# A change to a kernel

A Trainium2 kernel in raw Bass. Each change is traced through the code before it is run; then its result is given, and at the end why.

## The inputs

From the reference program:

~~~python
D_MODEL = 2048
BATCH = 1
SEQ = 256
DEPTH = 1
CTX_LEN = 256
GRID_W = 64
N_DIR = 2
MIX_WIDTH = D_MODEL
GLA_HEADS = 4
GLA_WIDTH = MIX_WIDTH // 2
GLA_DV = GLA_WIDTH // GLA_HEADS
GLA_DK = GLA_DV // 2
GLA_LR = 16
GLA_NORMALIZER = 16.0
MLSTM_HEADS = 4
MLSTM_WIDTH = MIX_WIDTH - GLA_WIDTH
MLSTM_DV = MLSTM_WIDTH // MLSTM_HEADS
MLSTM_DK = MLSTM_DV // 2
CHUNK = 64
D_FF = 128 * ((8 * D_MODEL // 3 + 127) // 128)
CONV_K = 3
EPS = 1e-6
PROJ_SIZES = (GLA_HEADS * GLA_DK, GLA_HEADS * GLA_DK, GLA_WIDTH, GLA_WIDTH, GLA_LR,
              MLSTM_HEADS * MLSTM_DK, MLSTM_HEADS * MLSTM_DK, MLSTM_WIDTH, MLSTM_WIDTH,
              N_DIR * 2 * MLSTM_HEADS)
PROJ_WIDTH = sum(PROJ_SIZES)
PROJ_SPLITS = tuple(int(s) for s in np.cumsum(PROJ_SIZES)[:-1])
DEPTH_2 = 2
PLE_DIM = 256
POOL_EXPAND = 2
E_POOL = POOL_EXPAND * D_MODEL
POOL_WINDOWS = (2, 4, 8, 16)
N_POOL_GROUPS = len(POOL_WINDOWS)
G_POOL = E_POOL // N_POOL_GROUPS
N_HEADS = D_MODEL // 128
V_DIM = 128
def setup_inputs(seed=0):
    out = dict(first_inputs(seed))
    for name, value in second_inputs(seed + 1).items():
        if name != "x":
            out[name + "_2"] = value
    return out
def setup_inputs(seed=0):
    import zlib
    import numpy as np
    out = dict(_drawn_inputs(seed))
    spreads = {}
    factors = {'mlstm_g_norm': 3.092,
     'conv_b': 8.0,
     'post_norm_2': 2.855,
     'pool_scale_2': 3.519,
     'mla_q_norm_2': 6.518,
     'mla_kv_norm_2': 4.033,
     'ple_norm_2': 23.098}
    for name, (base, spread) in spreads.items():
        noise = np.random.default_rng([zlib.crc32(name.encode()), seed]).standard_normal(out[name].shape)
        drawn = base * np.exp(spread * noise) if base else spread * noise
        out[name] = __import__('jax').numpy.asarray(drawn.astype(out[name].dtype))
    for name, factor in factors.items():
        out[name] = (out[name] * factor).astype(out[name].dtype)
    return out
~~~

## The kernel

This version passes the check below. Parts that the changes do not touch are left out, as marked.

~~~python
from contextlib import ExitStack
import numpy as np
import concourse.bass as bass
from concourse import mybir
F32 = mybir.dt.float32
F32R = mybir.dt.float32r
I32 = mybir.dt.int32
I8 = mybir.dt.int8
ALU = mybir.AluOpType
ACT = mybir.ActivationFunctionType
AX = mybir.AxisListType.X
P = 128
D = 2048
KD = D // P
T = 256
HEADS = 4
DK, DV = 128, 256
FF = 5504
KF = FF // P
EPS = 1e-6
NEG = -1e30
GRID_W = 64
GRID_H = T // GRID_W
WINDOWS = (2, 4, 8, 16)
NH = 16
SM_SCALE = (128 + 64) ** -0.5
# ... lines 27 to 63 left out
BASE, COUNT, EVAC = {}, {}, {}
_s, _e = len(FRONT), 0
for _n, _c, _v in PHASES:
    BASE[_n], COUNT[_n], EVAC[_n] = _s, _c, _e
# ... lines 68 to 95 left out
SHARED = {
    "sum": [(n, 1) for n in ("n1", "n2", "np", "nf", "post0", "ple0", "m", "q", "kv", "post1", "ple1")],
    "root": [(n, 1) for n in ("n1", "n2", "np", "nf", "post0", "ple0", "m", "q", "kv", "post1", "ple1")],
    "ssq": [(n, 1) for n in ("np", "ple0", "ple1")],
    "part": [(n, 4) for n in ("ple0", "ple1")],
# ... lines 101 to 106 stand in the diff
def reached(kind, name, n=0):
    names = [a for a, _ in SHARED[kind]]
    return sum(c for _, c in SHARED[kind][:names.index(name)]) + n
class Steps:
    def __init__(self, eng, sem, base=0):
        self.eng, self.sem, self.base, self.n = eng, sem, base, 0
# ... lines 113 to 120 left out
def turns(eng, n, tail=0, lead=0):
# ... lines 122 to 132 left out
def build(nc, A, out):
    with ExitStack() as ctx:
        sems = {}
        def sem(name):
            if name not in sems:
                sems[name] = ctx.enter_context(nc.semaphore(name))
            return sems[name]
# ... lines 140 to 147 left out
        mods = at("mods", 192, 67.5)
        eye = at("eye", P, 68.25)
        ones = at("ones", P, 68.75)
        ssq = at("ssq", T, 69.25)
        rs = at("rs", T, 70.25)
# ... lines 153 to 155 left out
        wk = lambda name, cols, kb, dt=F32, rows=P: at(name, cols, W0 + kb, dt, rows)
# ... lines 157 to 196 left out
        em = [wk("em0", T, 44), wk("em1", T, 45)]
# ... lines 198 to 200 left out
        msq = [wk("msq0", 2 * T, 96), wk("msq1", 2 * T, 98)]
# ... lines 202 to 220 stand in the diff
        up = [wk("up0", UPW, 128), wk("up1", UPW, 129.0625)]
        ws = [wk("ws0", UPW, 130.125), wk("ws1", UPW, 131.1875)]
        pf = wk("pf", T, 132.25)
        gt = [wk("gt0", 2 * T, 128), wk("gt1", 2 * T, 130)]
        O = wk("O", KD * T, 0)
# ... lines 226 to 229 left out
        sgt = [wk("sgt0", T, 54), wk("sgt1", T, 55)]
        nsq = [wk("nsq0", T, 86), wk("nsq1", T, 87)]
        psq = [wk("psq0", T, 88), wk("psq1", T, 89)]
# ... lines 233 to 239 stand in the diff
        cs = wk("cs", 2 * T, 28)
        sg2 = wk("sg2", 16 * T, 32)
# ... lines 242 to 254 left out
        pt = [wk("pt0", 384, 55.5), wk("pt1", 384, 57)]
# ... lines 256 to 265 stand in the diff
        PS = [ctx.enter_context(nc.psum_tensor(f"ps{i}", [P, 512], F32)) for i in range(8)]
        raw_loaded = [sem(f"raw_loaded{i}") for i in range(RING)]
        hi_ready, lo_ready = sem("hi_ready"), sem("lo_ready")
        halves_used = sem("halves_used")
        evacuated = sem("evacuated")
        def v(name, j=0, n=1):
            return vec[:, bass.ds(VEC[name] + j, n)] if not isinstance(j, int) else \
                vec[:, VEC[name] + j:VEC[name] + j + n]
        def blk(t, j, n=1):
            return t[:, bass.ds(j * T, n * T)] if not isinstance(j, int) else t[:, j * T:(j + n) * T]
# ... lines 276 to 286 left out
        def where(phase, i, r):
            return BASE[phase] + RING * i + r
# ... lines 289 to 322 left out
            sp.wait_ge(sem("gate1_used"), 1 + KD)
# ... lines 324 to 326 left out
        def _(act):
# ... lines 328 to 345 left out
            def root(name, dst, src, n, eps=v("eps")):
                act.wait_ge(sem("norm_sum"), reached("sum", name, 1))
                act.activation(dst, src, ACT.Sqrt, bias=eps, scale=1.0 / n).then_inc(sem("norm_root"), 1)
# ... lines 349 to 476 left out
                act.activation(neg_g[:, n * 512:(n + 1) * 512], PS[(7, 2, 0, 1)[n]][:, :], ACT.Copy).then_inc(sem("rep_ready"), 1)
            act.wait_ge(sem("rep_ready"), 4)
# ... lines 479 to 497 left out
            def y_hi(q):
                act.wait_ge(sem("operand_made"), reached("made", "y", q + 1))
                act.activation(blk(yh, 4 * q, 4), y_quad(q), ACT.Copy).then_inc(sem("operand_hi"), 1)
# ... lines 501 to 507 stand in the diff
                act.activation(blk(yg, 2 * h, 2), PS[h][:, :], ACT.Copy).then_inc(sem("gla_evac"), 1)
                act.activation(blk(osq, 2 * h, 2), PS[h][:, :], ACT.Square).then_inc(sem("gla_evac"), 1)
            act.dma_start(R[:, :], A["xt"][:, 0:KD * T]).then_inc(sem("R_loaded"), 16)
# ... lines 511 to 538 left out
            def ff_silu(j, b):
                act.wait_ge(sem("conv"), 9 * j + 9)
                act.activation(sil[b][:, :], acc[b][:, :], ACT.Silu, bias=v("conv_b", j)).then_inc(sem("ff_silu"), 1)
# ... lines 542 to 547 stand in the diff
                first = isinstance(i, int) and i == 0 and r < 2
                if r % 2 == 0:
                    if first:
# ... lines 551 to 565 stand in the diff
                act.activation(blk(xph, o), blk(R, o), ACT.Copy, scale=gp[:, o:o + 1]).then_inc(sem("operand_hi"), 1)
# ... lines 567 to 570 left out
                act.activation(psq[o % 2][:, :], blk(R, o), ACT.Square, scale=v("gfin", o)).then_inc(sem("down_sq"), 1)
# ... lines 572 to 578 left out
            for o in range(KD - 4, KD):
# ... lines 580 to 595 stand in the diff
                s = 4 * i + r
# ... lines 597 to 608 stand in the diff
            def after_block(tag, pj, squares, hi):
                proj(tag, pj, 0)
# ... lines 611 to 614 left out
            def gate(tag, tail=0):
                name = f"plegate{tag}"
# ... lines 617 to 622 stand in the diff
                        gated_hi(u - 1)
                if tag == 0:
                    gated_hi(KD - 1)
# ... lines 626 to 628 left out
            act.wait_ge(halves_used, 2 * (BASE["pool_out"]))
            p_operand(0, ptr0, pth0)
            for i, r in turns(act, 32):
# ... lines 632 to 638 stand in the diff
            act.dma_start(post[:, :], A["pos"]).then_inc(sem("pos_loaded"), 16)
            root("m", rs[:, :], PS[2][:, 0:T], D)
# ... lines 641 to 654 stand in the diff
                if s == 5:
                    act.wait_ge(sem("q_rot"), 1)
                for b in range(2):
                    dst = blk(qn, 4 * s + 2 * b, 2) if s < 4 else blk(qraw, 2 * b, 2)
# ... lines 659 to 675 left out
            for n in range(NH + 3):
                for k in g_slots_ended(n):
                    split("mla_g", k // 4, k % 4)
                if n < NH:
# ... lines 680 to 682 left out
                    for t, c in ((0, slice(0, P)), (1, slice(P, 3 * P))):
                        act.activation(p_[n % 3][:, c], s_[n % 2][:, c], ACT.Exp, bias=stat[:, 8 * n + t:8 * n + t + 1],
                                       scale=SM_SCALE, accum_out=stat[:, 8 * n + 2 + t:8 * n + 3 + t]).then_inc(sem("p_exp"), 1)
# ... lines 686 to 695 left out
                if n >= 3:
                    h = n - 3
                    act.wait_ge(sem("o_made"), h + 1)
                    act.activation(blk(y3h, h), yt[h % 2][:, :], ACT.Copy).then_inc(sem("y3_hi"), 1)
            p_operand(1, ptr1, pth1)
# ... lines 701 to 707 stand in the diff
        def _(dve):
# ... lines 709 to 964 left out
            dve.wait_ge(sem("rep_ready"), 4)
# ... lines 966 to 984 left out
            def gated_y(y, gain, first_gate, q, bank):
# ... lines 986 to 990 left out
# ... lines 991 to 997 stand in the diff
# ... lines 998 to 1054 left out
            for i, r in turns(dve, 16):
# ... lines 1056 to 1063 stand in the diff
            normed("n2", R, lambda b: amod[:, 2 * KD + b:2 * KD + b + 1], tn, x2h, x2l,
                   shift=lambda b: mview[:, 48 + b, 0:1])
# ... lines 1066 to 1076 stand in the diff
            TAPS = ((accb, 0), (acc, 1), (accb, 2), (acc, 3), (accb, 6), (acc, 5), (accb, 8), (acc, 7))
# ... lines 1078 to 1083 stand in the diff
                        dve.tensor_tensor(acc[b][:, :], acc[b][:, :], accb[b][:, :], ALU.add).then_inc(sem("conv"), 1)
# ... lines 1085 to 1092 left out
            for i, r in turns(dve, 2 * KF, lead=1):
                split("up", i, r)
                j, b = 2 * i + r // 2, r // 2
                first = isinstance(i, int) and i == 0 and r < 2
# ... lines 1097 to 1105 stand in the diff
                    if not first:
# ... lines 1107 to 1114 left out
            dve.tensor_tensor(gp[:, :], v("gfin", 0, KD), v("pre0", 0, KD), ALU.mult).then_inc(sem("gp_ready"), 1)
# ... lines 1116 to 1128 left out
            for s in range(4 * DOWN_SLOTS):
                split("down", s // RING, s % RING)
                q, k = s // DOWN_SLOTS, s % DOWN_SLOTS
                if q and k < 4:
                    down_rest(4 * (q - 1) + k)
# ... lines 1134 to 1144 stand in the diff
                down_sums(o)
            dve.wait_ge(sem("down_sum"), 2 * KD)
            dve.scalar_tensor_tensor(ssqn[:, :], ssq[:, :], EPS, ssqn[:, :], ALU.mult, ALU.add).then_inc(sem("ssq_ready"), 1)
# ... lines 1148 to 1150 left out
            for g in range(4):
                with dve.Fori(4 * g, 4 * g + 4) as i:
# ... lines 1153 to 1171 stand in the diff
                            dst, lag = ws[l % 2], 1 << l
                            st.done(dve.tensor_tensor(dst[:, 16:UPW], src[:, 16:UPW], src[:, 16 - lag:UPW - lag], ALU.add))
# ... lines 1174 to 1180 left out
            for i, r in turns(dve, 16):
# ... lines 1182 to 1184 left out
                dve.wait_ge(sem("y2_x"), s)
# ... lines 1186 to 1189 left out
                ins.then_inc(evacuated, 1)
                dve.wait_ge(sem("y2_hi"), s + 1)
# ... lines 1192 to 1199 stand in the diff
                for q in range(5):
# ... lines 1201 to 1210 left out
            def gated(tag, pj, tail=0):
                dve.memset(ssq[:, :], 0.0).then_inc(sem(f"gate{tag}_used"), 1)
# ... lines 1213 to 1220 stand in the diff
                        accumulate(Steps(dve, sem("square_steps"), reached("steps", "m") + 2 * u), blk(R, u), tmpg)
# ... lines 1222 to 1225 left out
                for i, r in turns(dve, 16, tail, lead=1):
                    split(f"plegate{tag}", i, r)
                    u = 4 * i + r
# ... lines 1229 to 1235 stand in the diff
                        next_rest(u - 2)
# ... lines 1237 to 1239 left out
                    next_rest(KD - 1)
# ... lines 1241 to 1249 stand in the diff
            own.done(dve.tensor_copy(ang[2][:, :], post[:, :]))
# ... lines 1251 to 1268 left out
            def rotate(d1, d2, x1, x2, signal=None):
# ... lines 1270 to 1276 left out
                ins.then_inc(sem(signal), 1) if signal else own.done(ins)
# ... lines 1278 to 1285 stand in the diff
                    accumulate(Steps(dve, sem("square_steps"), reached("steps", "q") + 2 * j), blk(ql, j), rt[3], ssq if j < 4 else ssqk)
# ... lines 1287 to 1345 left out
            p_rest(1, ptr1, pth1, ptl1)
# ... lines 1347 to 1352 stand in the diff
            gated(1, pj1, tail=4)
        @block.tensor
        def _(pe):
            def mm3(o, wh, wl, ah, al, start, stop, swap=False):
                kw = dict(skip_group_check=True)
                if swap:
                    pe.matmul(o, ah, wh, start=start, stop=False, **kw)
                    pe.matmul(o, ah, wl, start=False, stop=False, **kw)
                    return pe.matmul(o, al, wh, start=False, stop=stop, **kw)
# ... lines 1362 to 1367 stand in the diff
                for n in range(min(count, used)):
                    if n % (count // 2) == 0:
                        pe.wait_ge(lo_ready, 2 * s + n // (count // 2) + 1)
                    c = slice(n * SLOT // count, (n + 1) * SLOT // count)
                    ins = product(n, HI[p][:, c], LO[p][:, c])
# ... lines 1373 to 1392 stand in the diff
                src = ssq[:, :] if src is None else src
                o = PS[2][:, 0:T] if o is None else o
                pe.matmul(o, ones[:, :], src, start=True, stop=True, skip_group_check=True).then_inc(sem("norm_sum"), 1)
# ... lines 1396 to 1401 left out
                ins.then_inc(sem("norm_sum"), 1)
# ... lines 1403 to 1412 left out
                def product(n, h, l):
                    lo = (4 * (u % 4) + n) * MW + 2 * (3 - g)
                    c = cwin[:, lo:lo + 16]
                    pe.matmul(PS[6 + r % 2][0:16, :], c, h, start=u == MODS[r][0] and n == 0, stop=False, skip_group_check=True)
                    return pe.matmul(PS[6 + r % 2][0:16, :], c, l, start=False, stop=u == MODS[r][-1] and n == 3, skip_group_check=True)
# ... lines 1418 to 1519 left out
            ins.then_inc(sem("norm_sum"), 1)
# ... lines 1521 to 1549 left out
                    def product(n, h, l):
                        for tt in range(4):
                            kk, s = 4 * (k % 4) + n, tt // 2
                            c = slice((s * KD + kk) * T + (tt % 2) * P, (s * KD + kk) * T + (tt % 2 + 1) * P)
                            ins = mm3(PS[tt][:, :], h, l, xh[:, c], xl[:, c], kk == 0, kk == 15, swap=True)
                        return ins
# ... lines 1556 to 1608 left out
            pe.wait_ge(sem("rep_ready"), 4)
# ... lines 1610 to 1621 left out
            def ml_step(n):
# ... lines 1623 to 1626 left out
# ... lines 1627 to 1633 stand in the diff
                        pe.matmul(PS[4 + d][:, a * T:(a + 1) * T], V[:, vc:vc + P], W[:, t * T:(t + 1) * T], start=t == 0, stop=t == 3,
                                  skip_group_check=True)
# ... lines 1636 to 1672 left out
            group_sums(PS[2][:, 0:T], msq, "ml_sum")
# ... lines 1674 to 1685 stand in the diff
                if q >= 2 and j == 0:
                    pe.wait_ge(evacuated, EVAC["down"] + 4 * (q - 1))
                def product(n, h, l):
# ... lines 1689 to 1717 stand in the diff
                pe.wait_ge(evacuated, EVAC["group"] + u - 1)
# ... lines 1719 to 1738 stand in the diff
            add_squares("post0", ot, PS[2][:, 0:T], 1)
# ... lines 1740 to 1746 stand in the diff
# ... lines 1747 to 1757 left out
            for s in range(4):
                pe.wait_ge(evacuated, EVAC["uv"] + s - 1)
                def product(n, h, l):
                    for t in range(2):
                        c = slice((4 + n) * T + t * P, (4 + n) * T + (t + 1) * P)
                        ins = mm3(PS[2 * (s % 2) + t][:, :], h, l, lath[:, c], latl[:, c], n == 0, n == 3, swap=True)
                    return ins
# ... lines 1765 to 1767 left out
            for n in range(NH + 3):
# ... lines 1769 to 1801 left out
                if n >= 3:
# ... lines 1803 to 1810 left out
                    pe.matmul(o[:, P:T], vb, w[:, 2 * P:3 * P], start=False, stop=True,
                              skip_group_check=True).then_inc(sem("pv_done"), 1)
# ... lines 1813 to 1824 stand in the diff
# ... lines 1825 to 1840 left out
    A = {}
# ... lines 1842 to 1925 left out
~~~

## The check

Each version is built for the chip and then run in the instruction-level simulator with its race detector on. The run must end, and the outputs must be finite and agree with the reference within bounds. A version can fail by a data race, a semaphore race, a deadlock, NaN or inf, wrong values, a read of memory that it has not written, or a refusal by the build. The simulator fills memory that was never written with NaN and refuses most reads of bytes that still belong to an earlier tile.

## Change 1, to the kernel above

~~~diff
--- before.py
+++ after.py
@@ -101,6 +101,8 @@
     "squares": [("n1", 8), ("post0", 8), ("ple0", 4), ("ple1", 4)],
     "steps": [("n2", 32), ("m", 32), ("q", 8), ("kv", 8), ("post1", 32)],
 }
+SHARED["right"] = [("mix", 16), ("up", KF), ("down", 16), ("pool_in", 64), ("mla_in", 14), ("mla_out", 16), ("ple1", 16)]
+SHARED["whole"] = [("up", KF), ("pool_in", 64), ("mla_in", 14), ("ple1", 16)]
 SHARED["made"] = [("x1", 8), ("y", 4), ("n2", 4), ("lat", 2)]
 for _k in ("hi", "x"):
     SHARED[_k] = [("x1", 8), ("y", 4), ("n2", 4), ("np", 16), ("ple0", 4), ("m", 16), ("lat", 2), ("ple1", 4)]
@@ -202,19 +204,23 @@
         rgla = wk("rgla", T, 130)
         rml = [wk("rml0", T, 131), wk("rml1", T, 132)]
         onew = wk("onew", 7 * 32, 133)
-        yh, yl = wk("yh", 16 * T, 64, F32R), wk("yl", 16 * T, 80, F32R)
+        y = wk("y", 32 * T, 64, F32R)
+        yh, yl = y[:, 0:16 * T], y[:, 16 * T:32 * T]
         R = wk("R", KD * T, 134)
         tmpx = wk("tmpx", T, 118)
         tn = wk("tn", KD * T, 118)
-        x2h, x2l = wk("x2h", KD * T, 86, F32R), wk("x2l", KD * T, 102, F32R)
-        hh, hl = wk("hh", KF * T, 0, F32R), wk("hl", KF * T, 43, F32R)
+        x2 = wk("x2", 2 * KD * T, 86, F32R)
+        x2h, x2l = x2[:, 0:KD * T], x2[:, KD * T:2 * KD * T]
+        hx = wk("hx", 2 * KF * T, 0, F32R)
+        hh, hl = hx[:, 0:KF * T], hx[:, KF * T:2 * KF * T]
         pad = [wk("pad0", 6 * 66, 118), wk("pad1", 6 * 66, 120)]
         acc = [wk("acc0", T, 122), wk("acc1", T, 123)]
         accb = [wk("accb0", T, 128), wk("accb1", T, 129)]
         sil = [wk("sil0", T, 124), wk("sil1", T, 125)]
         ht = [wk("ht0", T, 126), wk("ht1", T, 127)]
         UPW = 16 + T
-        xph, xpl = wk("xph", KD * T, 96, F32R), wk("xpl", KD * T, 112, F32R)
+        xp = wk("xp", 2 * KD * T, 96, F32R)
+        xph, xpl = xp[:, 0:KD * T], xp[:, KD * T:2 * KD * T]
         ph, pl = wk("ph", 32 * T, 0, F32R), wk("pl", 32 * T, 32, F32R)
         sg = wk("sg", 32 * T, 64)
         y2h, y2l = wk("y2h", 32 * T, 64, F32R), wk("y2l", 32 * T, 96, F32R)
@@ -233,7 +239,8 @@
         ssqn, rs1 = wk("ssqn", T, 90), at("rs1", T, 69.25)
         gp, eps2 = wk("gp", KD, 92), wk("eps2", 1, 92.5)
         rsq = wk("rsq", T, 14.5)
-        xmh, xml = wk("xmh", KD * T, 96, F32R), wk("xml", KD * T, 112, F32R)
+        xm = wk("xm", 2 * KD * T, 96, F32R)
+        xmh, xml = xm[:, 0:KD * T], xm[:, KD * T:2 * KD * T]
         ql = wk("ql", 8 * T, 16)
         kpr = wk("kpr", 2 * T, 24)
         kp = wk("kp", 2 * T, 26)
@@ -256,10 +263,12 @@
         maska = wk("maska", 384, 132)
         yt = [wk("yt0", T, 59), wk("yt1", T, 60)]
         stat = wk("stat", 16 * 8, 61)
-        y3h, y3l = wk("y3h", 16 * T, 64, F32R), wk("y3l", 16 * T, 80, F32R)
+        y3 = wk("y3", 32 * T, 64, F32R)
+        y3h, y3l = y3[:, 0:16 * T], y3[:, 16 * T:32 * T]
         pj1 = wk("pj1", KD * T, 16)
         ot1 = wk("ot1", KD * T, 32)
-        fxh, fxl = wk("fxh", KD * T, 96, F32R), wk("fxl", KD * T, 112, F32R)
+        fx = wk("fx", 2 * KD * T, 96, F32R)
+        fxh, fxl = fx[:, 0:KD * T], fx[:, KD * T:2 * KD * T]
         pth1, ptl1, ptr1 = wk("pth1", 2 * T, 128, F32R), wk("ptl1", 2 * T, 130, F32R), wk("ptr1", 2 * T, 132)
         post = wk("post", T, 86, I32)
         ang = [wk(f"ang{i}", T, 87 + i) for i in range(4)]
@@ -501,7 +510,7 @@
             weights(0)
             for p in range(2):
                 act.wait_ge(sem("row_rep"), 5 + p)
-                act.activation(em[p][:, :], PS[4 + p][:, 0:T], ACT.Copy).then_inc(sem("em_ready"), 1)
+                act.activation(em[p][:, :], PS[4 + p][:, 0:T], ACT.Copy).then_inc(sem("rep_ready"), 1)
             weights(1)
             for h in range(HEADS):
                 act.wait_ge(sem("gla_out"), h + 1)
@@ -542,6 +551,13 @@
             def ff_hi(j, b):
                 act.wait_ge(sem("ff_made"), j + 1)
                 act.activation(blk(hh, j), ht[b][:, :], ACT.Copy).then_inc(sem("ff_hi"), 1)
+            def ff_value(j, b):
+                act.wait_ge(halves_used, 2 * (BASE["up"] + 2 * j + 2))
+                if not isinstance(j, int) or j >= 2:
+                    act.wait_ge(sem("ff_x"), j - 1)
+                act.activation(ht[b][:, :], PS[2 * b + 1][:, T:2 * T], ACT.Copy).then_inc(sem("value_right"), 1)
+            def inside(b):
+                return pad[b][:, :].rearrange("p (y x) -> p y x", x=66)[:, 1:1 + GRID_H, 1:1 + GRID_W]
             for i, r in turns(act, 2 * KF, lead=1):
                 split("up", i, r)
                 j, b = 2 * i + r // 2, r // 2
@@ -551,15 +567,18 @@
                         act.wait_ge(sem("pads_zeroed"), 1)
                     else:
                         ff_silu(j - 1, 1 - b)
+                        ff_value(j - 1, 1 - b)
                     act.wait_ge(halves_used, 2 * (where("up", i, r) + 1))
                     if not isinstance(i, int) or i:
                         act.wait_ge(sem("ff_silu"), j - 1)
-                    act.activation(pad[b][:, :].rearrange("p (y x) -> p y x", x=66)[:, 1:1 + GRID_H, 1:1 + GRID_W],
-                                   PS[r][:, 0:T].rearrange("p (y x) -> p y x", x=GRID_W), ACT.Copy).then_inc(sem("pad_ready"), 1)
-                    act.activation(acc[b][:, :], PS[r][:, 0:T], ACT.Copy, scale=v("conv_w", 9 * j + 4)).then_inc(sem("gate_used"), 1)
+                    act.activation(inside(b), PS[r][:, T:2 * T].rearrange("p (y x) -> p y x", x=GRID_W), ACT.Copy).then_inc(sem("right"), 1)
+                    act.wait_ge(sem("pad_made"), j + 1)
+                    act.activation(acc[b][:, :].rearrange("p (y x) -> p y x", x=GRID_W), inside(b), ACT.Copy,
+                                   scale=v("conv_w", 9 * j + 4)).then_inc(sem("gate_used"), 1)
                 elif not first:
                     ff_hi(j - 1, 1 - b)
             ff_silu(KF - 1, 0)
+            ff_value(KF - 1, 0)
             ff_hi(KF - 1, 0)
             def down_hi(o):
                 act.wait_ge(evacuated, EVAC["down"] + o + 1)
@@ -580,16 +599,18 @@
                 down_hi(o)
             for o in range(KD - 4, KD):
                 down_squares(o)
-            root("np", rs[:, :], PS[5][:, 0:T], D, eps2[:, :])
-            root("nf", rs1[:, :], PS[4][:, 0:T], D)
+            root("np", rs[:, :], PS[1][:, 0:T], D, eps2[:, :])
+            root("nf", rs1[:, :], PS[0][:, 0:T], D)
             with act.Fori(0, 16) as i:
                 for r in range(4):
                     split("pool_in", i, r)
                     u = 2 * i + r // 2
+                    act.wait_ge(halves_used, 2 * (where("pool_in", i, r) + 1))
+                    act.activation(blk(sg, u) if r % 2 else up[r // 2][:, 16:UPW], PS[4 + r][:, T:2 * T], ACT.Copy).then_inc(sem("right"), 1)
                     if r % 2:
+                        act.wait_ge(evacuated, EVAC["pool_in"] + (4 * i + (r + 1)))
                         act.wait_ge(sem("pool_made"), u + 1)
                         act.activation(blk(ph, u), pf[:, :], ACT.Copy).then_inc(sem("pool_hi"), 1)
-                        act.wait_ge(evacuated, EVAC["pool_in"] + (4 * i + (r + 1)))
                         act.activation(blk(sg, u), blk(sg, u), ACT.Silu).then_inc(sem("sg_ready"), 1)
             for i, r in turns(act, 16):
                 split("group", i, r)
@@ -597,12 +618,14 @@
                 act.wait_ge(evacuated, EVAC["group"] + s + 1)
                 act.activation(blk(y2h, 2 * s, 2), gt[r % 2][:, :], ACT.Copy).then_inc(sem("y2_hi"), 1)
             def p_operand(tag, ptr, pth):
-                act.dma_start(ptr[:, :], A["pt"][:, tag * 2 * T:(tag + 1) * 2 * T]).then_inc(sem(f"p{tag}_loaded"), 16)
-                act.wait_ge(sem(f"p{tag}_loaded"), 16)
-                act.activation(pth[:, :], ptr[:, :], ACT.Copy).then_inc(sem(f"p{tag}_hi"), 1)
+                act.dma_start(ptr[:, :], A["pt"][:, tag * 2 * T:(tag + 1) * 2 * T]).then_inc(sem("p_loaded"), 16)
+                act.wait_ge(sem("p_loaded"), 16 * (tag + 1))
+                act.activation(pth[:, :], ptr[:, :], ACT.Copy).then_inc(sem("p_hi"), 1)
             def proj(tag, pj, s):
                 split(f"proj{tag}", 0, s)
                 act.wait_ge(halves_used, 2 * (BASE[f"proj{tag}"] + s + 1))
+                if tag and not s:
+                    act.wait_ge(evacuated, EVAC["proj1"])
                 for b in range(4):
                     ins = act.activation(blk(pj, 8 * s + 2 * b, 2), PS[4 + b][:, :], ACT.Copy)
                 ins.then_inc(evacuated, 1)
@@ -617,6 +640,11 @@
                 for i, r in turns(act, 16, tail, lead=1):
                     u = 4 * i + r
                     split(name, i, r)
+                    if tag:
+                        act.wait_ge(halves_used, 2 * (where(name, i, r) + 1))
+                        if not isinstance(u, int) or u >= 2:
+                            act.wait_ge(sem("gate1_used"), u)
+                        act.activation(sgt[r % 2][:, :], PS[r % 2][:, T:2 * T], ACT.Copy).then_inc(sem("right"), 1)
                     act.wait_ge(evacuated, EVAC[name] + u + 1)
                     act.activation(sgt[r % 2][:, :], sgt[r % 2][:, :], ACT.Sigmoid).then_inc(sem(f"gate{tag}_ready"), 1)
                     if tag == 0 and (not isinstance(u, int) or u):
@@ -632,7 +660,7 @@
                 split("pool_out", i, r)
             for b in range(8):
                 act.wait_ge(sem("O_copied"), b + 1)
-                c = 2 * ((b + 4) % 8)
+                c = 2 * (7 - (b + 4) % 8)
                 act.activation(blk(ot, c, 2), blk(O, c, 2), ACT.Square).then_inc(sem("squares_ready"), 1)
             after_block(0, pj0, ot, gxh)
             gate(0)
@@ -641,14 +669,21 @@
             act.wait_ge(sem("ang_ready"), 1)
             act.activation(cs[:, T:2 * T], ang[0][:, :], ACT.Sin).then_inc(sem("rope_cs"), 1)
             act.activation(cs[:, 0:T], ang[1][:, :], ACT.Sin, bias=v("halfpi"), scale=-1.0).then_inc(sem("rope_cs"), 1)
+            def mla_right(j):
+                dst = blk(ql, j) if j < 8 else blk(kpr, j - 8) if j < 10 else blk(sg2, j - 10)
+                act.wait_ge(halves_used, 2 * (BASE["mla_in"] + j + 1))
+                act.activation(dst, PS[j % 2][:, T:2 * T], ACT.Copy).then_inc(sem("right"), 1)
             def gates_silu(first, count):
                 act.activation(blk(sg2, first, count), blk(sg2, first, count), ACT.Silu).then_inc(sem("sg2_ready"), 1)
             for j in range(14):
                 split("mla_in", j // 4, j % 4)
                 if j == 10:
+                    mla_right(j)
                     root("q", rsq[:, :], PS[2][:, 0:T], 512)
                     root("kv", rsk[:, :], PS[3][:, 0:T], 512)
                     round_hi("lat", lath, ql, 2)
+                else:
+                    mla_right(j)
             for s in range(6):
                 split("uq", s // 4, s % 4)
                 act.wait_ge(halves_used, 2 * (BASE["uq"] + s + 1))
@@ -701,7 +736,7 @@
             for i, r in turns(act, 16):
                 split("mla_out", i, r)
                 act.wait_ge(halves_used, 2 * (where("mla_out", i, r) + 1))
-                act.activation(blk(O, 4 * i + r), PS[r % 2][:, 0:T], ACT.Copy).then_inc(evacuated, 1)
+                act.activation(blk(O, 4 * i + r), PS[r % 2][:, T:2 * T], ACT.Copy).then_inc(sem("right"), 1)
             after_block(1, pj1, ot1, fxh)
             gate(1, tail=4)
         @block.vector
@@ -991,7 +1026,7 @@
                 dve.tensor_tensor(blk(y, 4 * q, 4), blk(y, 4 * q, 4), blk(gates, first_gate + 4 * q, 4), ALU.mult).then_inc(sem("operand_made"), 1)
             def denominators(p):
                 dve.wait_ge(sem("ml_done"), 4 * p + 4)
-                dve.wait_ge(sem("em_ready"), 2)
+                dve.wait_ge(sem("rep_ready"), 6)
                 den, r = PS[6][:, 0:T], rden[p][:, :]
                 own.done(dve.tensor_tensor(r, den, em[p][:, :], ALU.max))
                 own.wait()
@@ -1056,8 +1091,10 @@
                 split("mix_out", i, r)
                 u = 4 * i + r
                 dve.wait_ge(halves_used, 2 * (where("mix_out", i, r) + 1))
-                dve.scalar_tensor_tensor(blk(R, u), PS[r % 2][:, 0:T], mods[:, bass.ds(64 + 2 * u, 1)], blk(R, u),
-                                         ALU.mult, ALU.add).then_inc(evacuated, 1)
+                gate = mods[:, bass.ds(64 + 2 * u, 1)]
+                dve.scalar_tensor_tensor(blk(R, u), PS[r % 2][:, T:2 * T], gate, blk(R, u), ALU.mult, ALU.add).then_inc(sem("right"), 1)
+                dve.wait_ge(sem("right"), u + 1)
+                dve.scalar_tensor_tensor(blk(R, u), PS[r % 2][:, 0:T], gate, blk(R, u), ALU.mult, ALU.add).then_inc(evacuated, 1)
                 dve.wait_ge(evacuated, EVAC["mix_out"] + u + 1)
                 accumulate(Steps(dve, sem("square_steps"), reached("steps", "n2") + 2 * u), blk(R, u), tmpx)
             recip("n2", rs[:, :])
@@ -1066,11 +1103,11 @@
             own.done(dve.memset(pad[0][:, :], 0.0))
             dve.memset(pad[1][:, :], 0.0).then_inc(sem("pads_zeroed"), 1)
             def ff_product(j, b):
+                dve.wait_ge(sem("value_right"), j + 1)
+                dve.tensor_tensor(ht[b][:, :], ht[b][:, :], PS[2 * b + 1][:, 0:T], ALU.add).then_inc(sem("whole"), 1)
                 dve.wait_ge(sem("ff_silu"), j + 1)
-                dve.wait_ge(halves_used, 2 * (BASE["up"] + 2 * j + 2))
-                if not isinstance(j, int) or j >= 2:
-                    dve.wait_ge(sem("ff_x"), j - 1)
-                dve.tensor_tensor(ht[b][:, :], sil[b][:, :], PS[2 * b + 1][:, 0:T], ALU.mult).then_inc(sem("ff_made"), 1)
+                dve.wait_ge(sem("whole"), reached("whole", "up", 1) + j)
+                dve.tensor_tensor(ht[b][:, :], ht[b][:, :], sil[b][:, :], ALU.mult).then_inc(sem("ff_made"), 1)
             def ff_rest(j, b):
                 dve.wait_ge(sem("ff_hi"), j + 1)
                 dve.tensor_tensor(blk(hl, j), ht[b][:, :], blk(hh, j).bitcast(F32), ALU.subtract).then_inc(sem("ff_x"), 1)
@@ -1078,6 +1115,8 @@
             def conv(j, b, steps):
                 pv = pad[b][:, :].rearrange("p (y x) -> p y x", x=66)
                 for n in steps:
+                    if n == 1:
+                        dve.wait_ge(sem("gate_used"), j + 1)
                     if n >= 2:
                         dve.wait_ge(sem("conv"), 9 * j + (n if n == 8 else n - 1))
                     if n == 8:
@@ -1097,9 +1136,12 @@
                 if r % 2 == 0:
                     if not first:
                         ff_product(j - 1, 1 - b)
-                    dve.wait_ge(sem("gate_used"), j + 1)
+                    dve.wait_ge(sem("right"), reached("right", "up", 1) + j)
                     if not isinstance(j, int) or j >= 2:
                         dve.wait_ge(sem("conv"), 9 * j - 9)
+                    whole = pad[b][:, :].rearrange("p (y x) -> p y x", x=66)[:, 1:1 + GRID_H, 1:1 + GRID_W]
+                    dve.tensor_tensor(whole, whole, PS[r][:, 0:T].rearrange("p (y x) -> p y x", x=GRID_W), ALU.add).then_inc(sem("pad_made"), 1)
+                    dve.wait_ge(sem("pad_made"), j + 1)
                     conv(j, b, range(5))
                 else:
                     conv(j, b, range(5, 9))
@@ -1134,11 +1176,13 @@
                     down_sums(4 * (q - 1) + k)
                 if k == DOWN_SLOTS - 1:
                     dve.wait_ge(halves_used, 2 * (BASE["down"] + s + 1))
-                    for a in range(4):
-                        o = 4 * q + a
-                        c = slice((a % 2) * T, (a % 2 + 1) * T)
-                        dve.scalar_tensor_tensor(blk(R, o), PS[4 + 2 * (q % 2) + a // 2][:, c], mods[:, 160 + 2 * o:161 + 2 * o],
-                                                 blk(R, o), ALU.mult, ALU.add).then_inc(evacuated, 1)
+                    for c, signal in ((slice(T, 2 * T), sem("right")), (slice(0, T), evacuated)):
+                        for a in range(4):
+                            o = 4 * q + a
+                            if signal is evacuated:
+                                dve.wait_ge(sem("right"), reached("right", "down", o + 1))
+                            dve.scalar_tensor_tensor(blk(R, o), PS[4 - 4 * (q % 2) + a][:, c], mods[:, 160 + 2 * o:161 + 2 * o],
+                                                     blk(R, o), ALU.mult, ALU.add).then_inc(signal, 1)
             for o in range(KD - 4, KD):
                 down_rest(o)
             for o in range(KD - 4, KD):
@@ -1153,19 +1197,21 @@
                     for r in range(4):
                         split("pool_in", i, r)
                         u = 2 * i + r // 2
-                        if r == 3:
-                            dve.scalar_tensor_tensor(blk(R, i), blk(R, i), v("gfin", i), rs1[:, :], ALU.mult, ALU.mult)
                         if r % 2:
-                            dve.wait_ge(halves_used, 2 * (where("pool_in", i, r) + 1))
-                            dve.tensor_tensor(blk(sg, u), PS[r][:, 0:T], rs[:, :], ALU.mult).then_inc(evacuated, 1)
+                            dve.wait_ge(sem("right"), 4 * i + (reached("right", "pool_in", 1) + r))
+                            dve.tensor_tensor(blk(sg, u), blk(sg, u), PS[4 + r][:, 0:T], ALU.add).then_inc(sem("whole"), 1)
+                            dve.wait_ge(sem("whole"), 4 * i + (reached("whole", "pool_in", 1) + r))
+                            dve.tensor_tensor(blk(sg, u), blk(sg, u), rs[:, :], ALU.mult).then_inc(evacuated, 1)
                             dve.wait_ge(sem("pool_hi"), u + 1)
                             dve.tensor_tensor(blk(pl, u), pf[:, :], blk(ph, u).bitcast(F32), ALU.subtract).then_inc(sem("pool_x"), 1)
                             continue
                         buf = up[r // 2]
                         st = Steps(dve, sem("window_steps"), 8 * sum(range(2, g + 2)) + (g + 2) * (u - 8 * g))
-                        dve.wait_ge(halves_used, 2 * (where("pool_in", i, r) + 1))
+                        dve.wait_ge(sem("right"), 4 * i + (reached("right", "pool_in", 1) + r))
+                        dve.tensor_tensor(buf[:, 16:UPW], buf[:, 16:UPW], PS[4 + r][:, 0:T], ALU.add).then_inc(sem("whole"), 1)
+                        dve.wait_ge(sem("whole"), 4 * i + (reached("whole", "pool_in", 1) + r))
                         dve.wait_ge(sem("pool_x"), u)
-                        dve.tensor_tensor(buf[:, 16:UPW], PS[r][:, 0:T], rs[:, :], ALU.mult).then_inc(evacuated, 1)
+                        dve.tensor_tensor(buf[:, 16:UPW], buf[:, 16:UPW], rs[:, :], ALU.mult).then_inc(evacuated, 1)
                         dve.wait_ge(evacuated, EVAC["pool_in"] + (4 * i + (r + 1)))
                         src = buf
                         for l in range(g + 1):
@@ -1192,8 +1238,8 @@
                 dve.tensor_tensor(blk(y2l, 2 * s, 2), gt[r % 2][:, :], blk(y2h, 2 * s, 2).bitcast(F32),
                                   ALU.subtract).then_inc(sem("y2_x"), 1)
             def p_rest(tag, ptr, pth, ptl):
-                dve.wait_ge(sem(f"p{tag}_hi"), 1)
-                dve.tensor_tensor(ptl[:, :], ptr[:, :], pth[:, :].bitcast(F32), ALU.subtract).then_inc(sem(f"p{tag}_x"), 1)
+                dve.wait_ge(sem("p_hi"), tag + 1)
+                dve.tensor_tensor(ptl[:, :], ptr[:, :], pth[:, :].bitcast(F32), ALU.subtract).then_inc(sem("p_x"), 1)
             def after_block(tag, squares, xh_, xl_):
                 split(f"proj{tag}", 0, 0)
                 recip(f"post{tag}", rs[:, :])
@@ -1213,8 +1259,8 @@
                 dve.wait_ge(sem(f"gate{tag}_used"), 1)
                 def finish(u, b):
                     dve.wait_ge(sem(f"gate{tag}_ready"), u + 1)
-                    dve.tensor_tensor(sgt[b][:, :], sgt[b][:, :], blk(pj, u), ALU.mult).then_inc(sem(f"gate{tag}_mult"), 1)
-                    dve.wait_ge(sem(f"gate{tag}_mult"), u + 1)
+                    dve.tensor_tensor(sgt[b][:, :], sgt[b][:, :], blk(pj, u), ALU.mult).then_inc(sem("gate_mult"), 1)
+                    dve.wait_ge(sem("gate_mult"), u + (KD * tag + 1))
                     dve.tensor_tensor(blk(R, u), blk(R, u), sgt[b][:, :], ALU.add).then_inc(sem(f"gate{tag}_used"), 1)
                     if tag == 0:
                         dve.wait_ge(sem(f"gate{tag}_used"), u + 2)
@@ -1229,7 +1275,13 @@
                     dve.wait_ge(halves_used, 2 * (where(f"plegate{tag}", i, r) + 1))
                     if not isinstance(u, int) or u >= 2:
                         dve.wait_ge(sem(f"gate{tag}_used"), u)
-                    dve.tensor_tensor(sgt[r % 2][:, :], PS[r % 2][:, 0:T], rs[:, :], ALU.mult).then_inc(evacuated, 1)
+                    if tag:
+                        dve.wait_ge(sem("right"), reached("right", "ple1", 1) + u)
+                        dve.tensor_tensor(sgt[r % 2][:, :], sgt[r % 2][:, :], PS[r % 2][:, 0:T], ALU.add).then_inc(sem("whole"), 1)
+                        dve.wait_ge(sem("whole"), reached("whole", "ple1", 1) + u)
+                        dve.tensor_tensor(sgt[r % 2][:, :], sgt[r % 2][:, :], rs[:, :], ALU.mult).then_inc(evacuated, 1)
+                    else:
+                        dve.tensor_tensor(sgt[r % 2][:, :], PS[r % 2][:, 0:T], rs[:, :], ALU.mult).then_inc(evacuated, 1)
                     if not isinstance(u, int) or u >= 1:
                         finish(u - 1, (r + 1) % 2)
                     if tag == 0 and (not isinstance(u, int) or u >= 2):
@@ -1241,9 +1293,12 @@
             p_rest(0, ptr0, pth0, ptl0)
             for i, r in turns(dve, 32):
                 split("pool_out", i, r)
+                if r % 2:
+                    b = 2 * i + r // 2
+                    dve.scalar_tensor_tensor(blk(R, b), blk(R, b), v("gfin", b), rs1[:, :], ALU.mult, ALU.mult)
             dve.wait_ge(halves_used, 2 * (BASE["pool_out"] + 32))
             for b in (4, 5, 6, 7, 0, 1, 2, 3):
-                dve.tensor_copy(blk(O, 2 * b, 2), PS[b][:, :]).then_inc(sem("O_copied"), 1)
+                dve.tensor_copy(blk(O, 2 * (7 - b), 2), PS[b][:, :]).then_inc(sem("O_copied"), 1)
             after_block(0, ot, gxh, gxl)
             gated(0, pj0)
             dve.wait_ge(sem("pos_loaded"), 16)
@@ -1278,8 +1333,10 @@
             for j in range(14):
                 split("mla_in", j // 4, j % 4)
                 dst = blk(ql, j) if j < 8 else blk(kpr, j - 8) if j < 10 else blk(sg2, j - 10)
-                dve.wait_ge(halves_used, 2 * (BASE["mla_in"] + j + 1))
-                dve.tensor_tensor(dst, PS[j % 2][:, 0:T], rs[:, :], ALU.mult).then_inc(evacuated, 1)
+                dve.wait_ge(sem("right"), reached("right", "mla_in", j + 1))
+                dve.tensor_tensor(dst, dst, PS[j % 2][:, 0:T], ALU.add).then_inc(sem("whole"), 1)
+                dve.wait_ge(sem("whole"), reached("whole", "mla_in", j + 1))
+                dve.tensor_tensor(dst, dst, rs[:, :], ALU.mult).then_inc(evacuated, 1)
                 if j < 10:
                     dve.wait_ge(evacuated, EVAC["mla_in"] + j + 1)
                 if j < 8:
@@ -1347,6 +1404,8 @@
             for i, r in turns(dve, 16):
                 split("mla_out", i, r)
                 u = 4 * i + r
+                dve.wait_ge(sem("right"), reached("right", "mla_out", 1) + u)
+                dve.tensor_tensor(blk(O, u), blk(O, u), PS[r % 2][:, 0:T], ALU.add).then_inc(evacuated, 1)
                 dve.wait_ge(evacuated, EVAC["mla_out"] + u + 1)
                 accumulate(Steps(dve, sem("square_steps"), reached("steps", "post1") + 2 * u), blk(O, u), tmpq)
             after_block(1, ot1, fxh, fxl)
@@ -1362,6 +1421,11 @@
                 pe.matmul(o, wh, ah, start=start, stop=False, **kw)
                 pe.matmul(o, wh, al, start=False, stop=False, **kw)
                 return pe.matmul(o, wl, ah, start=False, stop=stop, **kw)
+            def mm2(bank, h, l, pair, k, start, stop):
+                kw = dict(skip_group_check=True)
+                o = PS[bank][:, :].rearrange("p (s t) -> p s t", s=2)
+                pe.matmul(o, h, pair[:, :, k, :], start=start, stop=False, **kw)
+                return pe.matmul(o[:, 0, :], l, pair[:, 0, k, :], start=False, stop=stop, **kw)
             def slot(phase, i, r, product, count=BLOCKS, used=BLOCKS):
                 s = where(phase, i, r)
                 p = (BASE[phase] + r) % PAIR
@@ -1373,20 +1437,24 @@
                     if n == count // 2 - 1:
                         ins.then_inc(halves_used, 1)
                 ins.then_inc(halves_used, 1)
-            def out_block(phase, i, r, ah, al, bank, operand=None):
+            def halves_of(t, n):
+                return t[:, :].rearrange("p (s k t) -> p s k t", s=2, k=n)
+            def out_block(phase, i, r, ah, al, bank, operand=None, pair=None):
                 def product(n, h, l):
                     if operand and isinstance(i, int) and i + r == 0:
                         if operand in ("m", "np"):
                             pe.wait_ge(sem("operand_rest"), reached("x", operand, n + 1))
                         elif n % 4 == 0:
                             pe.wait_ge(sem("operand_rest"), reached("x", operand, n // 4 + 1))
+                    if pair is not None:
+                        return mm2(bank, h, l, pair, n, n == 0, n == 15)
                     return mm3(PS[bank][:, 0:T], h, l, blk(ah, n), blk(al, n), n == 0, n == 15)
                 slot(phase, i, r, product)
-            def out_major(phase, i, r, ah, al, operand=None):
+            def out_major(phase, i, r, ah, al, operand=None, pair=None):
                 u = 4 * i + r
                 if not isinstance(u, int) or EVAC[phase] + u - 1 > 0:
                     pe.wait_ge(evacuated, EVAC[phase] + u - 1)
-                out_block(phase, i, r, ah, al, r % 2, operand)
+                out_block(phase, i, r, ah, al, r % 2, operand, pair)
             def sum_squares(name, kind, o=None, src=None):
                 done = dict(SHARED[kind])[name]
                 pe.wait_ge(sem({"steps": "square_steps", "ssq": "ssq_ready"}[kind]), reached(kind, name, done))
@@ -1627,7 +1695,7 @@
                 if n >= 2:
                     pe.wait_ge(sem("num_evac"), n - 1)
                 else:
-                    pe.wait_ge(sem("em_ready"), n + 1)
+                    pe.wait_ge(sem("rep_ready"), 5 + n)
                 for a in range(2):
                     for t in range(4):
                         vc = t * 2048 + 1024 + h * DV + a * P
@@ -1674,12 +1742,12 @@
             pe.wait_ge(sem("rml_ready"), 2)
             group_rep(3, (0, 1), rml[1], "norm_rep")
             for i, r in turns(pe, 16, lead=1):
-                out_major("mix_out", i, r, yh, yl, "y")
+                out_major("mix_out", i, r, yh, yl, "y", halves_of(y, KD))
             sum_squares("n2", "steps")
             for i, r in turns(pe, 2 * KF, lead=1):
                 if not isinstance(i, int) or i:
-                    pe.wait_ge(sem("ff_made" if r % 2 else "gate_used"), 2 * i + (r // 2 - 1))
-                out_block("up", i, r, x2h, x2l, r, "n2")
+                    pe.wait_ge(sem("ff_made" if r % 2 else "pad_made"), 2 * i + (r // 2 - 1))
+                out_block("up", i, r, x2h, x2l, r, "n2", halves_of(x2, KD))
             for s in range(4 * DOWN_SLOTS):
                 q, j = s // DOWN_SLOTS, 4 * (s % DOWN_SLOTS)
                 units = min(4, KF - j)
@@ -1689,29 +1757,33 @@
                     k, a = j + n // 4, n % 4
                     if q == 0 and a == 0 and k in (0, KF - 2, KF - 1):
                         pe.wait_ge(sem("ff_x"), max(k, KF - 3) + 1)
-                    return mm3(PS[4 + 2 * (q % 2) + a // 2][:, (a % 2) * T:(a % 2 + 1) * T], h, l, blk(hh, k), blk(hl, k),
-                               k == 0 and a % 2 == 0, False)
+                    return mm2(4 - 4 * (q % 2) + a, h, l, halves_of(hx, KF), k, k == 0, False)
                 slot("down", s // RING, s % RING, product, used=4 * units)
-            def k_major(phase, ah, al):
+            def k_major(phase, ah, al, last_operand):
                 def one(i, r, u, first=False):
-                    return slot(phase, i, r, lambda n, h, l: mm3(
-                        PS[n // 2][:, (n % 2) * T:(n % 2 + 1) * T], h, l, blk(ah, u), blk(al, u), first and n % 2 == 0, False))
+                    def product(n, h, l):
+                        if first and n == 12:
+                            pe.wait_ge(evacuated, EVAC["group"] + 16)
+                        return mm3(PS[7 - n // 2][:, (n % 2) * T:(n % 2 + 1) * T], h, l, blk(ah, u), blk(al, u), first and n % 2 == 0, False)
+                    return slot(phase, i, r, product)
                 for r in range(4):
                     one(0, r, r, first=r == 0)
+                last_operand()
                 n = COUNT[phase] // 4
                 with pe.Fori(1, n) as i:
                     for r in range(4):
                         one(i, r, 4 * i + r)
                 for u in range(4 * n, COUNT[phase]):
                     one(n, u % 4, u)
+            pe.wait_ge(evacuated, EVAC["down"] + 12)
             for i, r in turns(pe, 64, lead=1):
                 if not isinstance(i, int) or i:
                     pe.wait_ge(evacuated, EVAC["pool_in"] + (4 * i + (r - 3)))
-                out_block("pool_in", i, r, xph, xpl, r, "np")
+                out_block("pool_in", i, r, xph, xpl, 4 + r, "np", halves_of(xp, KD))
                 if isinstance(i, int) and i + r == 0:
                     pe.wait_ge(sem("ssq_ready"), reached("ssq", "np", 1))
-                    pe.matmul(PS[5][:, 0:T], ones[:, :], ssqn[:, :], start=True, stop=True, skip_group_check=True).then_inc(sem("norm_sum"), 1)
-                    pe.matmul(PS[4][:, 0:T], ones[:, :], ssq[:, :], start=True, stop=True, skip_group_check=True).then_inc(sem("norm_sum"), 1)
+                    pe.matmul(PS[1][:, 0:T], ones[:, :], ssqn[:, :], start=True, stop=True, skip_group_check=True).then_inc(sem("norm_sum"), 1)
+                    pe.matmul(PS[0][:, 0:T], ones[:, :], ssq[:, :], start=True, stop=True, skip_group_check=True).then_inc(sem("norm_sum"), 1)
             for i, r in turns(pe, 16):
                 u = 4 * i + r
                 pe.wait_ge(sem("pool_x"), 8 * i + 8)
@@ -1719,20 +1791,20 @@
                 slot("group", i, r, lambda n, h, l: mm3(
                     PS[r % 2][:, (n // 8) * T:(n // 8 + 1) * T], h, l, blk(ph, 8 * i + n % 8), blk(pl, 8 * i + n % 8),
                     n % 8 == 0, n % 8 == 7))
-            pe.wait_ge(sem("y2_x"), 16)
-            k_major("pool_out", y2h, y2l)
+            pe.wait_ge(sem("y2_x"), 15)
+            k_major("pool_out", y2h, y2l, lambda: pe.wait_ge(sem("y2_x"), 16))
             def proj(tag, pth, ptl, s):
                 if s:
                     pe.wait_ge(evacuated, EVAC[f"proj{tag}"] + 1)
                 slot(f"proj{tag}", 0, s, lambda n, h, l: mm3(
                     PS[4 + n // 4][:, (n // 2 % 2) * T:(n // 2 % 2 + 1) * T], h, l, blk(pth, n % 2), blk(ptl, n % 2),
                     n % 2 == 0, n % 2 == 1))
-            def gate(tag, gh, gl, tail=0):
+            def gate(tag, gh, gl, tail=0, pair=None):
                 for i, r in turns(pe, 16, tail, lead=1):
-                    out_major(f"plegate{tag}", i, r, gh, gl, f"ple{tag}")
+                    out_major(f"plegate{tag}", i, r, gh, gl, f"ple{tag}", pair)
                     if isinstance(i, int) and i + r == 0:
                         sum_squares(f"ple{tag}", "ssq")
-            pe.wait_ge(sem("p0_x"), 1)
+            pe.wait_ge(sem("p_x"), 1)
             pe.wait_ge(sem("O_copied"), 4)
             proj(0, pth0, ptl0, 0)
             pe.wait_ge(sem("O_copied"), 8)
@@ -1740,7 +1812,7 @@
             proj(0, pth0, ptl0, 1)
             gate(0, gxh, gxl)
             for j in range(14):
-                out_major("mla_in", j // 4, j % 4, xmh, xml, "m")
+                out_major("mla_in", j // 4, j % 4, xmh, xml, "m", halves_of(xm, KD))
                 if j == 0:
                     sum_squares("m", "steps")
                 if j == 10:
@@ -1813,12 +1885,12 @@
             pe.wait_ge(sem("y3_x"), 16)
             pe.wait_ge(evacuated, EVAC["mla_out"])
             for i, r in turns(pe, 16):
-                out_major("mla_out", i, r, y3h, y3l)
-            pe.wait_ge(sem("p1_x"), 1)
+                out_major("mla_out", i, r, y3h, y3l, None, halves_of(y3, KD))
+            pe.wait_ge(sem("p_x"), 2)
             proj(1, pth1, ptl1, 0)
             sum_squares("post1", "steps")
             proj(1, pth1, ptl1, 1)
-            gate(1, fxh, fxl, tail=4)
+            gate(1, fxh, fxl, 4, halves_of(fx, KD))
 def blocks(w, outs=None):
     k, n = w.shape
     return w.reshape(k // P, P, n // P, P).transpose(2, 1, 0, 3)
~~~

### Trace

1. The diff in order.
 - SHARED gains "right" (16, 43, 16, 64, 14, 16, 16) and "whole" (43, 64, 14, 16).
 - The hi/lo pairs y, x2, hx, xp, xm, y3 and fx become one tile each.
 - `em_ready` folds into `rep_ready`.
 - ACT `up`: new `ff_value` and `inside`, right halves, `pad_made`.
 - The np/nf sums move to PS[1]/PS[0].
 - ACT pool_in copies into sg/up. `p_*` semaphores merge.
 - `proj` gains a wait. gate(1), mla_in and mla_out get right copies.
 - The O order is mirrored.
 - DVE adds the left half in mix_out, up, down, pool_in, plegate1, mla_in and mla_out.
 - The rs1 scaling of R moves to pool_out. `gate_mult` merges.
 - PE gains `mm2`. Banks change for down (4-4*(q%2)+a), pool_in (4+r) and pool_out (7-n//2).

2. Does each merged tile keep its bytes? x2 at 86 is 2*16*256*4 = 32 KiB, so its second half begins at 102, the old x2l. hx: 43*256*4 = 43 KiB, second half at 43. y 64/80, xp, xm and fx 96/112 and y3 64/80 also match. No byte moves.

3. `mm2`: the moving operand `pair[:, :, k, :]` is 2x256 = 512 columns, one full 2 KiB bank. Left gets h*ah, right h*al; the second matmul adds l*ah on the left. Left plus right equals the three old products. `start` is set only on the first matmul of the bank, and the Trainium skill's PSUM page says `first_mm` clears the whole bank's bits, which is right here as the bank holds one group. Output and moving shapes agree.

4. `rep_ready`: ACT raises it 4 times, then for em[0] and em[1]. ACT is strict FIFO, so 5 and 6 mean em[0] and em[1]. PE's `5 + n` and DVE's 6 match.

5. "right" has two incrementing engines. Bases: up 16, down 59, pool_in 75, mla_in 139, mla_out 153, ple1 169. DVE raises the 16 of mix; ACT's first in up waits on halves_used, which needs operands made from the whole R, hence after. DVE's down increments follow its own waits for all 43. ACT's pool_in increments follow the np operands, made after down. Later ones are all ACT's. These waits cannot be met by another phase.

6. mix_out u=0: right at 1, left waits 1, evacuated. PE at u=2 waits EVAC+1, covering both reads of bank 0. R's read-after-write is closed by `dve.wait_ge(sem("right"), u + 1)`.

7. up, j=0: ACT copies the right half into pad[0], right=17; DVE waits 17, adds PS[0][0:T], pad_made=1; ACT waits 1 and fills acc[0]; conv n=1, the first step on acc, waits gate_used 1. Step 0 touches accb only.
 At j=1: ACT silu(0), value(0), then pad; DVE product(0) waits value_right 1 and ff_silu 1. Can these two deadlock? ACT silu(0) needs conv 9, which DVE issued in its odd turn for j=0; nothing DVE waits on there needs ACT's j=1 turn. No cycle.
 Overwrite of ht[b]: ff_x >= j-1 means j-2 is finished. Overwrite of pad[b]: silu(j-2) waited for its conv.
 PE at i=5, r=0 waits pad_made 9, so gate 8 in bank 0 is read; r=1 waits ff_made 9. Last j=42 is finished by the calls after the loop.

8. down: q=0 uses banks 4-7, q=1 banks 0-3. Are banks 0-3 still being read from up? q=0 at k=42 waits ff_x 43, after every up read. q=2 waits EVAC+4, q=3 EVAC+8; evacuated rises only after the four right reads on the same DVE queue. The left pass waits "right" per o, so R is ordered.

9. pool_in banks 4-7: the new wait EVAC["down"]+12 covers q=2. The sums to PS[1], PS[0] wait ssq_ready, after q=3 was evacuated. norm_sum order np then nf matches the roots.
 ACT's write into up[r//2]: could DVE still be reading it? At (i,0) ACT has passed `pool_made` 2i in the previous turn, so u=2i-2 and 2i-1 are done. At i=0 the tail of down is behind halves_used. The zeroing of columns 0:16 lies in omitted lines; the new write covers only 16:UPW.
 sg(u) at 64 KiB overlays hl; halves_used for pool_in follows PE's last down matmul. sg(26) overlays ssqn at 90, but i=13 is long after.
 ACT's odd turn waits evacuated before pool_made: DVE's odd turn evacuates before waiting pool_hi, and its window work precedes that turn. No cycle.

10. The rs1 scaling: b = 2*i + r//2 on odd r for i 0..7 gives 0..15 once each. rs1 shares 69.25 with ssq; the next ssq write shown is the memset in `gated`, after pool_out. The last scaling carries no increment, yet the later O_copied increments lead through ACT squares, PE sum, root and back to DVE's recip, so later reads of R are ordered.

11. pool_out: n=0 goes to bank 7, n=12 to bank 1, where PE waits EVAC["group"]+16; banks 4-7 are free because group waited pool_x 32. Slots 0-3 use u 0-3, covered by y2_x 15; the rest wait 16. Bank b goes to O block 2*(7-b); the ACT square uses the same order. The first four copies free banks 4-7 for proj0. The body of add_squares is omitted, so whether it waits per block cannot be read.

12. mla_in: j=0 right=140, DVE waits 140, adds, waits whole, multiplies. j=10: ACT copies before the roots and `round_hi`, so they cannot hold DVE's j=10 back. Destinations have a single reader path. mla_out: PE waits EVAC["mla_out"] and y3_x 16 before filling banks 0/1; DVE's evacuated increments finish before proj1's by the new ACT wait. That wait needs from ACT only increments already issued.

13. gate(1): sgt[b] at u waits gate1_used u = memset plus finishes 0..u-2. DVE does finish(u-2) in turn u-1, needing ACT's sigmoid of turn u-2. No cycle. ACT's PSUM read precedes DVE's by "right". gate_mult target 16*tag+u+1 fits, and p_loaded 32, p_hi 2 and p_x 2 fit.

14. No new instruction has two PSUM inputs, and none puts ACT and DVE on one bank unordered. The riskiest new access is ACT's copy into up/sg in pool_in, closed for `up` by the pool_made wait one turn earlier; next is the mirrored square order against the unprinted add_squares. No fault was found, so the forecast is that the run ends with correct values.

Verdict before the run: it passes the check (chance of passing: 83 in 100).

### Result

The version passed the check. It also gave the right result on a Trainium2 chip.

## Why change 1 passed

A near version failed with a semaphore race:

~~~text
SemaphoreRace: Activation (I-4187) increments semaphore 107:evacuated from 186 to 187 and is not ordered after DVE (I-20057)'s wait for it >= 185, which can be met by DVE (I-8599) (incremented it to 185) and also by this update: on hardware the wait may pass after either.
~~~

From that version to this one:

~~~diff
--- before.py
+++ after.py
@@ -625,4 +625,6 @@
                 split(f"proj{tag}", 0, s)
                 act.wait_ge(halves_used, 2 * (BASE[f"proj{tag}"] + s + 1))
+                if tag and not s:
+                    act.wait_ge(evacuated, EVAC["proj1"])
                 for b in range(4):
                     ins = act.activation(blk(pj, 8 * s + 2 * b, 2), PS[4 + b][:, :], ACT.Copy)
~~~

The fragile place is the handover of `evacuated` from `mla_out` to `proj1`. The change moves the sixteen `mla_out` increments from ACT's copy to DVE's `dve.tensor_tensor(blk(O, u), blk(O, u), PS[r % 2][:, 0:T], ALU.add).then_inc(evacuated, 1)`. ACT still makes the next increment, in `proj1`.

PE does not order the two fully. Its last `mla_out` turn, u=15, waits only for `EVAC[phase] + u - 1`, which is EVAC plus 14. As far as PE's `evacuated` waits go, the `halves_used` wait in `proj` therefore leaves DVE's last two waits, EVAC plus 15 and plus 16, and the last increments that they count, unordered with ACT's increment. PE's `lo_ready` wait in `slot` rests on `split`, whose body is not printed; the message shows that it does not order the wait for 185 either.

The message fits these counts. ACT raises 186 to 187, and DVE's wait for 185 can also be met by that update. Likely 185 is u=14 and `EVAC["proj1"]` is 186. An early pass would let `accumulate` read `blk(O, u)` before the add has finished.

The near version differs only by `act.wait_ge(evacuated, EVAC["proj1"])` under `if tag and not s:`. With it, ACT increments only after all sixteen DVE adds. The message reports an increment that is not ordered after the wait; such an increment races only when it is not ordered after the increments that the wait counts either. Before the change, ACT made both sets of increments in its own order.

The trace in hindsight. Step 12 decided it: "DVE's evacuated increments finish before proj1's by the new ACT wait". It did not count why PE's waits fall short (EVAC plus 14 of 16), and step 14 ranked the `pool_in` copy as riskiest instead. Step 9 left columns 0:16 of `up` to omitted lines, and step 11 left the body of `add_squares` there; the pass settles both doubts for the simulator, and the right result on the chip agrees.

To carry over. When a phase's increments of a shared semaphore move to another engine, check that the next phase's increments are ordered after that phase's waits or after the increments that those waits count, for instance by a wait for the full count of that phase, counting how far the PE's own waits reach.
